# A change to a kernel

A Trainium2 kernel in raw Bass. Each change is traced through the code before it is run; then its result is given, and at the end why.

## The inputs

From the reference program:

~~~python
D_MODEL = 1024
BATCH = 1
SEQ = 512
DEPTH = 1
D_MIX = D_MODEL
EPS = 1e-6
GLA_HEADS = 4
GLA_DK = D_MODEL // 32
GLA_DV = D_MODEL // 16
GLA_QK = GLA_HEADS * GLA_DK
GLA_W = GLA_HEADS * GLA_DV
GLA_RANK = 16
GLA_TAU = 16.0
GLA_CHUNK = 64
FNET_GROUPS = 4
FNET_DG = D_MODEL // 16
FNET_W = FNET_GROUPS * FNET_DG
MLA_HEADS = 8
MLA_NOPE = D_MODEL // 16
MLA_ROPE = D_MODEL // 32
MLA_V = D_MODEL // 16
MLA_Q_RANK = D_MODEL // 4
MLA_KV_RANK = D_MODEL // 8
MLA_W = MLA_HEADS * MLA_V
ROPE_THETA = 10000.0
Q_BLOCK = 128
IN_SPLITS = (GLA_QK, GLA_QK, GLA_W, GLA_W, GLA_RANK, GLA_RANK, FNET_W, MLA_Q_RANK, MLA_KV_RANK, MLA_ROPE)
IN_WIDTH = GLA_QK * 2 + GLA_W * 2 + GLA_RANK * 2 + FNET_W + MLA_Q_RANK + MLA_KV_RANK + MLA_ROPE
N_GROUPS = 4
EXPERTS_PER_GROUP = 8
N_EXPERTS = N_GROUPS * EXPERTS_PER_GROUP
TOP_K = 2
D_EXPERT = D_MODEL // 4
kernel_name = "hybrid_gla_fnet_mla_hmoe_encoder"
~~~

The reference program's inputs, by name, type and shape:

~~~text
x: float32 [1, 512, 1024]
positions: int32 [1, 512]
norm1_g: float32 [1, 1024]
w_in: float32 [1, 1024, 1472]
gla_wa_f: float32 [1, 16, 128]
gla_ba_f: float32 [1, 128]
gla_wa_b: float32 [1, 16, 128]
gla_ba_b: float32 [1, 128]
gla_norm_g: float32 [1, 64]
fnet_w: float32 [1, 4, 64, 64]
mla_q_norm_g: float32 [1, 256]
mla_w_uq: float32 [1, 256, 768]
mla_kv_norm_g: float32 [1, 128]
mla_w_ukv: float32 [1, 128, 1024]
w_out: float32 [1, 1024, 1024]
norm2_g: float32 [1, 1024]
moe_w_rg: float32 [1, 1024, 4]
moe_b_rg: float32 [1, 4]
moe_w_re: float32 [1, 1024, 32]
moe_b_re: float32 [1, 32]
moe_w_gate: float32 [1, 32, 1024, 256]
moe_w_up: float32 [1, 32, 1024, 256]
moe_w_down: float32 [1, 32, 256, 1024]
final_norm_g: float32 [1024]
~~~

## The kernel

This version passes the check below. Parts that the changes do not touch are left out, as marked.

~~~python
from contextlib import ExitStack
import numpy as np
import concourse.bass as bass
from concourse import mybir
F32 = mybir.dt.float32
I32 = mybir.dt.int32
ALU = mybir.AluOpType
ACT = mybir.ActivationFunctionType
AX = mybir.AxisListType.X
P = 128
D = 1024
S = 512
T = S // P
C = D // P
EPS = 1e-6
GQ, GK, GV, GG, GA, FU, CQ, CKV, KR, W_IN = 0, 128, 256, 512, 768, 800, 1056, 1312, 1440, 1472
GH, GDK, GDV, TAU, CHUNK = 4, 32, 64, 16.0, 64
NCH = S // CHUNK
FREQ = S // 2 + 1
MH, NOPE, ROPE, MV = 8, 64, 32, 64
QD = NOPE + ROPE
HALF = ROPE // 2
NG, EPG, NE, DE = 4, 8, 32, 256
BLOCK = 64
RING = 4
FIRST = RING + 3
GATHERED = tuple(range(2, NE // 2))
OVB = S // BLOCK
STACK, ONE_UP, SMALL = 65, 65 + NG + NE, 65 + NG + NE + BLOCK
EMPTY = 4096.0
NBIG = -1.0e30
MAGIC = 12582912.0
TWO_PI_PARTS = (6.28125, 0.0019350051879882812, 3.019916e-07, -1.9551e-11)
def psum_plan():
    plan, fills, frees = {}, [0] * 8, [0] * 8
    def use(key, bank, readers=1, fill=1):
        fills[bank] += fill
        before = frees[bank]
        frees[bank] += readers
        plan[key] = (bank, fills[bank], before, frees[bank])
    turn = [0]
    def ring(key, readers=1):
        use(key, turn[0] % 8, readers)
        turn[0] += 1
# ... lines 45 to 79 left out
    for t in range(T):
        for d in range(2):
            ring(("att", t, d))
    for h in range(MH):
        ring(("qT", h))
    for t in range(T):
        ring(("o", t))
    for kind, i in attention_order():
        if kind == "S":
            use(("S", i), i % 3)
        elif kind == "mT":
            use(("mT", i), (3, 4, 5, 7)[i])
        elif kind == "PT":
            use(("PT", i), 3 + i % 3)
        elif i % 4 == 0:
            use(("O", i // 4), 6 + i // 4 % 2, fill=0)
    turn[0] = 0
    def late(key):
        use(key, 2 + turn[0] % 6)
        turn[0] += 1
    for step in OUT_ORDER:
        if step[0] == "T":
            late(("x2T", step[1], 0))
            late(("x2T", step[1], 1))
        elif step[0] not in ("pick", "norm"):
            late(step)
    late("count")
    late("listT")
    return plan, fills, frees
OUT_ORDER = [("out", 0, 0), ("out", 0, 1), ("out", 1, 0), ("T", 0), ("norm", 0), ("out", 1, 1), ("Lf", 0),
             ("out", 2, 0), ("L", 0), ("T", 1), ("norm", 1), ("out", 2, 1), ("Lf", 1), ("pos", 0), ("T", 2), ("norm", 2),
             ("L", 1), ("out", 3, 0), ("pos", 1), ("Lf", 2), ("L", 2), ("out", 3, 1), ("pos", 2), ("T", 3), ("pick", 0),
             ("Lf", 3), ("norm", 3), ("L", 3), ("pick", 1), ("pick", 2), ("pos", 3), ("pick", 3)]
def attention_order():
    steps = []
    for i in range(T * MH + 5):
        if i < T * MH:
            steps.append(("S", i))
        if i == 2:
            steps += [("mT", c) for c in range(4)]
        if i >= 6 and i % 2 == 0:
            steps.append(("AV", (i - 6) // 2))
        if 0 <= i - 3 < T * MH:
            steps.append(("PT", i - 3))
    return steps
def picked(pair):
    return pair not in GATHERED
def picks(pair):
    return sum(picked(q) for q in range(pair + 1))
def shape_constants():
    k = np.arange(S)
    ang = 2.0 * np.pi * ((k[:, None] * k[None, :]) % S) / S
    dft = np.stack([np.cos(ang), np.sin(ang)])[:, :, 0:FREQ] / np.sqrt(S)
    k = np.arange(64)
    ang = 2.0 * np.pi * ((k[:, None] * k[None, :]) % 64) / 64
    chan = np.zeros((P, 2, P))
    for g in range(2):
# ... lines 137 to 153 left out
    rank = np.tile(np.arange(NE) - 100.0, (P, 1))
    return {"c_rank": rank.astype(f), "c_ident": np.eye(P, dtype=f), "c_dft": dft.astype(f), "c_chan": chan.astype(f),
            "c_mask": mask.astype(np.int32), "c_tri": tri.astype(f), "c_small": small.astype(f)}
def encoder_kernel(nc, d, out):
    ctx = ExitStack()
    with ctx:
        def sb(name, shape, dt=F32):
            return ctx.enter_context(nc.sbuf_tensor(name, shape, dt))
        def sem(name):
            return ctx.enter_context(nc.semaphore(name))
        PLAN, FILLS, FREES = psum_plan()
        x_v = d["x"].rearrange("b (t p) n -> p (b t) n", p=P)
        out_v = out.rearrange("b (t p) n -> p (b t) n", p=P)
        w_in_v = d["w_in"][0].rearrange("(p c) n -> p c n", c=C)
        w_out_v = d["w_out"][0].rearrange("(c p) n -> p c n", c=C)
        w_gate_v = d["moe_w_gate"][0].rearrange("e (p c) n -> e p (c n)", c=C)
        w_up_v = d["moe_w_up"][0].rearrange("e (p c) n -> e p (c n)", c=C)
        w_down_v = d["moe_w_down"][0].rearrange("e (c p) n -> e p c n", c=2)
        x2_d = nc.dram_tensor("x2_scratch", (S, D), F32, kind="Internal").ap()
        list_d = nc.dram_tensor("list_scratch", (NE * S, 1), F32, kind="Internal").ap()
        y_d = nc.dram_tensor("y_scratch", (2 * S, D), F32, kind="Internal").ap()
        xres_d = nc.dram_tensor("xres_scratch", (S, D), F32, kind="Internal").ap()
        x2_rows = x2_d.rearrange("t (h n) -> (t h) n", h=2)
        y_rows = y_d.rearrange("t (h n) -> (t h) n", h=2)
        X = sb("X", [P, T, D])
        MIX = sb("MIX", [P, T, D])
        XT = sb("XT", [P, C * S])
        WO = sb("WO", [P, C * D])
        EW = sb("EW", [P, RING, 3, C * DE])
        G = sb("G", [P, 5632])
# ... lines 184 to 201 left out
        sidx = sb("sidx", [P, NE], I32)
        dest = sb("dest", [P, T, 2], I32)
        nmax = sb("nmax", [P, 1], I32)
        def view(region, start, shape):
            n = 1
            for s in shape:
                n *= s
            ap = region[:, start:start + n]
            if len(shape) == 1:
                return ap
            names = "abcd"[:len(shape)]
            return ap.rearrange(f"p ({' '.join(names)}) -> p {' '.join(names)}",
                                **{k: s for k, s in zip(names[1:], shape[1:])})
        xnT = view(XT, 0, (C, S))
        att = view(XT, 0, (T, GH, P))
        kend_tok = view(XT, 2048, (2, T, P))
        state = view(XT, 3072, (2, NCH, GDV))
        wof = WO[:, :]
        dft = view(WO, 0, (2, T, FREQ))
        AB = view(WO, 4096, (2, 2, S))
        gexp = view(WO, 6144, (2, 2, S))
        q_diag = view(WO, 0, (2, T, GH, P))
        state_diag = view(WO, 4096, (2, NCH, GH, GDV))
        osq = view(XT, 2048, (T, GH * GDV))
        w_out_sb = view(WO, 0, (C, D))
        ew01 = EW[:, 0:2].rearrange("p r w n -> p (r w n)")
        ew23 = EW[:, 2:4].rearrange("p r w n -> p (r w n)")
        w_in_sb = view(ew01, 0, (C, W_IN))
        qT = view(ew01, 0, (MH, S))
        kT = view(ew01, 4096, (MH, S))
        V = view(ew01, 8192, (T, MH * MV))
        fw = view(ew01, 10240, (2, P))
        chan = view(ew01, 10496, (2, P))
        fM = view(ew01, 10752, (2, 2, P))
        rtmp = view(ew01, 11264, (4, MH, HALF))
        ucq = view(ew23, 0, (T, 512))
        vg = view(ew23, 2048, (T, 512))
        ckr = view(ew23, 4096, (T, 160))
        krp = view(ew23, 4736, (T, QD))
        w_uq = view(ew23, 5120, (2, MH * QD))
        w_ukv = view(ew23, 6656, (MH, NOPE + MV))
        cqT = view(ew23, 7680, (2, S))
        ckvT = view(ew23, 8704, (S,))
        qs = view(ew23, 9216, (T, MH, QD))
        qg = view(G, 0, (S,))
        kg = view(G, 512, (S,))
        la = view(G, 1024, (2, S))
        cum = view(G, 2048, (2, S))
        qdec = view(G, 3072, (2, S))
# ... lines 251 to 272 left out
        dec = sb("dec", [P, 2, NCH])
        xeT = view(WO, 6144, (2, C, P))
        sel = view(G, 4608, (2, T, 2, BLOCK))
        sel0 = view(G, 2560, (T, 2, BLOCK))
        Y = view(G, 2560, (2, 512))
# ... lines 278 to 281 left out
        xg = [G[:, 2048:2560], G[:, 4608:5120]]
        gu_at = [EW[:, s, 0:2].rearrange("p w n -> p (w n)") for s in range(RING)]
        gu_at += [WO[:, 0:2 * C * DE], XT[:, 0:2 * C * DE], X[:, :, :].rearrange("p t n -> p (t n)")]
        dn_at = [EW[:, s, 2] for s in range(RING)] + [WO[:, 2 * C * DE:3 * C * DE], G[:, 0:C * DE],
                                                      MIX[:, 0:2, :].rearrange("p t n -> p (t n)")]
        lg = view(G, 0, (T, NG + NE))
# ... lines 288 to 300 left out
        banks = [ctx.enter_context(nc.psum_tensor(f"bank{b}", [P, 512], F32)) for b in range(8)]
# ... lines 302 to 311 left out
        wout_landed = sem("wout_landed")
# ... lines 313 to 319 left out
        squares_ready = sem("squares_ready")
# ... lines 321 to 348 left out
        SQ2, SQ3 = T + 2 * T + GH, 3 * T + 2 * T + GH
# ... lines 350 to 397 left out
        out_stored = sem("out_stored")
        def open_bank(key):
            b, _, before, _ = PLAN[key]
            if before:
                nc.tensor.wait_ge(bank_free[b], before)
            return banks[b]
        def close_bank(ins, key):
            ins.then_inc(bank_full[PLAN[key][0]], 1)
        def filled(eng, key):
            b, full, _, _ = PLAN[key]
            eng.wait_ge(bank_full[b], full)
            return banks[b]
        def free_bank(ins, key):
            ins.then_inc(bank_free[PLAN[key][0]], 1)
        def drained(eng, key):
            b, _, _, after = PLAN[key]
            eng.wait_ge(bank_free[b], after)
        def linker(eng, chain):
            count = [0]
            def link(ins):
                count[0] += 1
                ins.then_inc(chain, 1)
                eng.wait_ge(chain, count[0])
            return link
        N_CONSTS = 13
        block = ctx.enter_context(nc.Block())
        @block.sync
        def _(sp):
# ... lines 426 to 447 left out
                             (tri[:, :, :], d["c_tri"]),
                             (rank[:, :], d["c_rank"]),
                             (wr[:, :, 0:NG], d["moe_w_rg"][0].rearrange("(p c) n -> p c n", c=C)),
                             (wr[:, :, NG:NG + NE], d["moe_w_re"][0].rearrange("(p c) n -> p c n", c=C)),
                             (rbias[:, 0:NG], d["moe_b_rg"][0].partition_broadcast(P)),
                             (rbias[:, NG:], d["moe_b_re"][0].partition_broadcast(P))):
                sp.dma_start(dst, src).then_inc(consts_landed, 16)
            sp.dma_start(w_uq, d["mla_w_uq"][0].rearrange("(p c) n -> p c n", c=2)).then_inc(mla_w_landed, 16)
            sp.dma_start(w_ukv.rearrange("p a b -> p (a b)"), d["mla_w_ukv"][0]).then_inc(mla_w_landed, 16)
            for i in range(2):
                sp.dma_start(dft[:, i], d["c_dft"][i].rearrange("(t p) n -> p t n", p=P)).then_inc(dft_landed, 16)
            sp.wait_ge(fill_ready, 1)
            sp.dma_start(list_d.rearrange("(p n) o -> p (n o)", p=P), lfill[:, :]).then_inc(list_filled, 16)
            sp.wait_ge(fnetw_zero, 1)
            for g in range(4):
                r = slice(64 * (g % 2), 64 * (g % 2) + 64)
                sp.dma_start(fw[r, g // 2, r], d["fnet_w"][0, g]).then_inc(fnet_landed, 16)
            sp.dma_start(chan, d["c_chan"]).then_inc(fnet_landed, 16)
            drained(sp, "krT")
            for h in range(1, MH):
                sp.dma_start(kT[NOPE:QD, h, :], kT[NOPE:QD, 0, :]).then_inc(krope_copied, 16)
            drained(sp, ("fy", T - 1))
            sp.wait_ge(gla_out, 1)
            sp.dma_start(g2b, d["norm2_g"][0].partition_broadcast(P)).then_inc(g2_landed, 16)
            sp.dma_start(w_out_sb[:, 0:C // 2], w_out_v[:, 0:C // 2]).then_inc(wout_landed, 16)
            sp.dma_start(w_out_sb[:, C // 2:], w_out_v[:, C // 2:]).then_inc(wout_landed, 16)
            def load_gate_up(place, e):
                one = isinstance(e, int)
                for w, src in enumerate((w_gate_v, w_up_v)):
                    sp.dma_start(gu_at[place][:, w * C * DE:(w + 1) * C * DE],
                                 src[e] if one else src[e].rearrange("e p n -> p (e n)")).then_inc(gu_landed[place], 16)
            def load_down(place, e):
                one = isinstance(e, int)
                sp.dma_start(dn_at[place].rearrange("p (c n) -> p c n", c=2),
                             w_down_v[e] if one else w_down_v[e].rearrange("e p c n -> p (e c) n")).then_inc(dn_landed[place], 16)
            for h in range(MH):
                drained(sp, ("qT", h))
            for s in (2, 3):
                load_gate_up(s, s)
                load_down(s, s)
            for t in range(T):
                drained(sp, ("O", t))
            for s in (0, 1):
                load_gate_up(s, s)
                load_down(s, s)
            for t in range(T):
                if t == T - 1:
                    for u in range(T):
                        for n in range(2):
                            drained(sp, ("out", u, n))
                    load_gate_up(RING, RING)
                    load_down(RING, RING)
                sp.wait_ge(x2_ready, t + 1)
                sp.dma_start(x2_d[t * P:(t + 1) * P, :], MIX[:, t, :]).then_inc(x2_stored, 16)
                sp.dma_start(xres_d[t * P:(t + 1) * P, :], X[:, t, :]).then_inc(x_spilled, 16)
            for t in range(T):
                drained(sp, ("Lf", t))
            load_gate_up(RING + 1, RING + 1)
            sp.wait_ge(x_spilled, 16 * T)
            load_gate_up(RING + 2, RING + 2)
            sp.wait_ge(nmax_ready, 1)
            load_down(RING + 1, RING + 1)
            sp.wait_ge(gu_full, 1)
            load_gate_up(0, FIRST)
            sp.wait_ge(gu_full, 2)
            load_gate_up(1, FIRST + 1)
            sp.wait_ge(xe_full, 4)
            sp.wait_ge(x2_stored, 16 * T)
            load_down(RING + 2, RING + 2)
            sp.wait_ge(y_full, 1)
            load_down(0, FIRST)
            for e in range(FIRST + 2, NE):
                sp.wait_ge(gu_full, e - FIRST + 1)
                load_gate_up(e % FIRST, e)
                sp.wait_ge(y_full, e - FIRST)
                load_down((e - 1) % FIRST, e - 1)
            sp.wait_ge(y_full, NE - FIRST)
            load_down((NE - 1) % FIRST, NE - 1)
            sp.wait_ge(gu_full, NE - FIRST + RING - 1)
            for t in range(T):
                sp.dma_start(X[:, t, :], xres_d[t * P:(t + 1) * P, :]).then_inc(x_back[t], 16)
# ... lines 529 to 552 left out
        def _(pe):
            pe.wait_ge(first_landed, 64)
            for t in range(T):
                pe.wait_ge(x_landed[t], 16)
                for c in range(C):
# ... lines 558 to 560 left out
                    if t == T - 1:
                        close_bank(mm, ("xT", c))
            def by_feature(key, col, width):
                ps = open_bank(key)
                for c in range(C):
                    mm = pe.matmul(ps[0:width, :], w_in_sb[:, c, col:col + width], xnT[:, c, :],
                                   start=(c == 0), stop=(c == C - 1))
                close_bank(mm, key)
            def by_token(key, t, col, width):
                ps = open_bank(key)
                for c in range(C):
                    mm = pe.matmul(ps[:, 0:width], xnT[:, c, t * P:(t + 1) * P], w_in_sb[:, c, col:col + width],
                                   start=(c == 0), stop=(c == C - 1))
                close_bank(mm, key)
# ... lines 575 to 693 left out
            for t in range(T):
# ... lines 695 to 700 left out
                for dd in range(2):
                    for u in range(2):
                        n = 2 * t + u
                        if n != (0 if dd == 0 else NCH - 1):
                            mm = pe.matmul(ps[CHUNK * u:CHUNK * (u + 1), 0:GH * GDV],
                                           qdec[:, dd, n * CHUNK:(n + 1) * CHUNK],
# ... lines 707 to 716 left out
            for kind, i in attention_order():
                if kind == "S":
                    ps = open_bank(("S", i))
                    tq, h = i // MH, i % MH
                    close_bank(pe.matmul(ps[:, :], qT[0:QD, h, tq * P:(tq + 1) * P], kT[0:QD, h, :],
                                         start=True, stop=True), ("S", i))
                elif kind == "mT":
                    if i == 0:
                        pe.wait_ge(gla_out, 1)
# ... lines 726 to 730 left out
                    close_bank(mm, ("mT", i))
                elif kind == "PT":
                    pe.wait_ge(norm_ready, i + 1)
                    ps = open_bank(("PT", i))
                    for kc in range(T):
                        mm = pe.transpose(ps[:, kc * P:(kc + 1) * P], probs[:, i % 4, kc * P:(kc + 1) * P], ident[:, :])
                    close_bank(mm, ("PT", i))
                else:
                    tq, hp = i // 4, i % 4
                    if hp == 0:
                        ps_o = open_bank(("O", tq))
                    drained(pe, ("PT", 2 * i))
                    drained(pe, ("PT", 2 * i + 1))
                    for kc in range(T):
                        for u in range(2):
                            h = 2 * hp + u
                            mm = pe.matmul(ps_o[MV * u:MV * (u + 1), hp * P:(hp + 1) * P],
                                           V[:, kc, h * MV:(h + 1) * MV],
                                           probsT[:, (2 * i + u) % 4, kc * P:(kc + 1) * P],
                                           start=(kc == 0), stop=(kc == T - 1))
                    mm.then_inc(av_done, 1)
            for t in range(T):
                drained(pe, ("O", t))
            for c in range(4):
                drained(pe, ("mT", c))
            pe.wait_ge(wout_landed, 32)
            pe.wait_ge(wr_scaled, 1)
            for step in OUT_ORDER:
                kind, t = step[0:2]
                if kind == "out":
                    n = step[2]
                    ps = open_bank(step)
                    for c in range(C):
                        mm = pe.matmul(ps[:, :], xnT[:, c, t * P:(t + 1) * P], w_out_sb[:, c, n * 512:(n + 1) * 512],
                                       start=(c == 0), stop=(c == C - 1))
                    close_bank(mm, step)
                elif kind == "T":
                    drained(pe, ("out", t, 0))
                    drained(pe, ("out", t, 1))
                    for q in range(2):
                        ps = open_bank(("x2T", t, q))
                        for j in range(4):
                            c = 4 * q + j
                            mm = pe.transpose(ps[:, j * P:(j + 1) * P], X[:, t, c:D:C], ident[:, :])
                        close_bank(mm, ("x2T", t, q))
                elif kind == "Lf":
                    drained(pe, ("x2T", t, 0))
                    drained(pe, ("x2T", t, 1))
                    ps = open_bank(step)
                    for c in range(C):
                        half = slice(64 * (c % 2), 64 * (c % 2) + 64)
                        mm = pe.matmul(ps[half, 0:P], wr[:, c, :], xnT[:, c, t * P:(t + 1) * P],
                                       start=(c < 2), stop=(c >= C - 2))
                    close_bank(mm, step)
                elif kind == "L":
                    drained(pe, ("Lf", t))
                    ps = open_bank(step)
                    close_bank(pe.matmul(ps[:, 0:NG + NE], lf[:, t % 2], small[:, STACK:ONE_UP], start=True, stop=True), step)
                elif kind == "pick":
                    pe.wait_ge(sel_ready, t + 1)
                    pe.wait_ge(x2_ready, t + 1)
# ... lines 792 to 794 left out
                    for c in range(C):
                        mm = pe.matmul(banks[c // 4][:, c % 4 * P:(c % 4 + 1) * P], MIX[:, t, c * P:(c + 1) * P],
                                       sel0[:, t].rearrange("p e s -> p (e s)"), start=(t == 0 and c % 4 == 0),
                                       stop=(t == T - 1 and c % 4 == 3), skip_group_check=True)
                        if t == T - 1 and c % 4 == 3:
                            mm.then_inc(xe_full, 1)
                elif kind == "pos":
                    pe.wait_ge(picks_ready, t + 1)
                    ps = open_bank(step)
                    for u in range(t + 1):
                        mm = pe.matmul(ps[:, 0:NE], tri[:, 1 if u < t else 0, :], mska[:, u, :],
                                       start=(u == 0), stop=(u == t))
                    close_bank(mm, step)
# ... lines 808 to 811 left out
            def select(half, buf):
                for j in range(4):
                    c = 4 * half + j
                    for t in range(T):
                        mm = pe.matmul(banks[half][:, j * P:(j + 1) * P], MIX[:, t, c * P:(c + 1) * P],
                                       sel[:, buf, t].rearrange("p e s -> p (e s)"), start=(t == 0), stop=(t == T - 1))
                return mm
            def tokens(buf, bank):
                for j in range(4):
                    mm = pe.transpose(banks[bank][:, j * P:(j + 1) * P], xg[buf][:, j * P:(j + 1) * P], ident[:, :])
                return mm
            def gate_up(place, par, buf):
                bank = banks[2 + par]
                wv = gu_at[place].rearrange("p (w c n) -> p w c n", w=2, c=C)
                for c in range(C):
                    for m in range(2):
                        mm = pe.matmul(bank[BLOCK * m:BLOCK * (m + 1), 0:2 * P].rearrange("p (w n) -> p w n", w=2),
                                       xeT[:, buf, c, par * BLOCK:(par + 1) * BLOCK],
                                       wv[:, :, c, m * P:(m + 1) * P], start=(c == 0), stop=(c == C - 1))
                return mm
            def transpose_h(par):
                return pe.transpose(banks[6 + par][:, 0:P], hg[:, par], ident[:, :])
            def down(place, par):
                bank = banks[4 + par]
                wv = dn_at[place].rearrange("p (c n) -> p c n", c=2)
                for m in range(2):
                    for q in range(2):
                        mm = pe.matmul(bank[BLOCK * q:BLOCK * (q + 1), :], hT[:, par, m, :],
                                       wv[:, m, q * 512:(q + 1) * 512], start=(m == 0), stop=(m == 1))
                return mm
            def expert(e, r, pick, turns, place, loads, prev, prev_loads):
                known = isinstance(e, int)
                par = r % 2
# ... lines 845 to 869 left out
            def last_down(e, place, loads, par):
                pe.wait_ge(dn_landed[place], loads * 16)
                pe.wait_ge(hT_ready, e + 1)
                if not (isinstance(e, int) and e < 2):
                    pe.wait_ge(y_ready, e - 1)
                down(place, par).then_inc(y_full, 1)
            def place(e):
                return e % FIRST, e // FIRST + 1
            def known_expert(e):
                nxt = e // 2 + 1
                expert(e, e % 4, picked(nxt), picks(nxt) + T - 1 if picked(nxt) else nxt + 1 - picks(nxt), *place(e), *place(e - 1))
# ... lines 881 to 902 left out
        def _(act):
            link = linker(act, act_chain)
            norms = [0]
            def root_guess(dst, src):
                norms[0] += 1
                act.wait_ge(var_ready, norms[0])
                link(act.activation(dst, src, ACT.Ln))
                act.activation(dst, dst, ACT.Exp, scale=-0.5).then_inc(guess_ready, 1)
            act.preload_act_table_set("natural_log_exp_and_others")
            def square_x(t):
                act.wait_ge(x_landed[t], 16)
                act.activation(junk, X[:, t, :], ACT.Square, accum_out=stat[:, t:t + 1]).then_inc(squares_ready, 1)
                act.wait_ge(squares_ready, t + 1)
            square_x(0)
            square_x(1)
# ... lines 918 to 928 left out
            def copy_ckr(t):
                ps = filled(act, ("ckr", t))
                free_bank(act.activation(ckr[:, t, :], ps[:, 0:160], ACT.Copy, scale=stat[:, 8 + t:9 + t]), ("ckr", t))
                drained(act, ("ckr", t))
                act.activation(squares_out[:, 0:128], ckr[:, t, 0:128], ACT.Square, accum_out=stat[:, 20 + t:21 + t]).then_inc(squares_ready, 1)
                act.wait_ge(squares_ready, T + 2 * t + 1)
                drained(act, ("ucq", t))
                act.activation(squares_out, ucq[:, t, 256:512], ACT.Square, accum_out=stat[:, 16 + t:17 + t]).then_inc(squares_ready, 1)
                act.wait_ge(squares_ready, T + 2 * t + 2)
            act.wait_ge(rstd_ready, T)
            copy_ckr(0)
# ... lines 940 to 974 left out
            for i in (0, 2):
                ps = filled(act, ("AB", i))
                act.activation(AB[:, i // 2, i % 2, FREQ:], ps[:, S - FREQ:0:-1], ACT.Copy,
                               scale=1.0 if i < 2 else -1.0)
                free_bank(act.activation(AB[:, i // 2, i % 2, 0:FREQ], ps[:, 0:FREQ], ACT.Copy), ("AB", i))
            ps = filled(act, "M")
# ... lines 981 to 992 left out
            for dd in range(2):
                drained(act, ("kv", dd, 0))
                drained(act, ("kv", dd, 1))
                ns = slice(1, NCH) if dd == 0 else slice(0, NCH - 1)
                for h in range(GH):
                    rows = slice(GDK * h, GDK * (h + 1))
# ... lines 999 to 1003 left out
            for t in range(T):
                ps = filled(act, ("o", t))
                act.activation(osq[:, t], ps[:, 0:GH * GDV], ACT.Square).then_inc(squares_ready, 1)
            root_guess(rgla[:, 1], rgla[:, 0])
            for i in range(T * MH + 3):
                if i < T * MH:
                    ps = filled(act, ("S", i))
                    act.wait_ge(neg_max, i + 1)
                    if i >= 4:
                        act.wait_ge(bank_full[PLAN[("PT", i - 4)][0]], PLAN[("PT", i - 4)][1])
                    free_bank(act.activation(probs[:, i % 4], ps[:, :], ACT.Exp, bias=nm[:, i:i + 1],
                                             accum_out=rs[:, i:i + 1]), ("S", i))
                if i == 2:
                    for c in range(0, 4, 2):
                        ps = filled(act, ("mT", c))
                        free_bank(act.activation(xnT[:, c, :], ps[:, :], ACT.Copy), ("mT", c))
                j = i - 3
                if j >= 0:
                    ps = filled(act, ("PT", j))
                    if j >= 4:
                        act.wait_ge(av_done, (j - 4) // 2 + 1)
                    free_bank(act.activation(probsT[:, j % 4], ps[:, :], ACT.Copy), ("PT", j))
            for step in OUT_ORDER:
                kind, t = step[0:2]
                if kind == "out":
                    n = step[2]
                    drained(act, step)
                    act.activation(sqj[:, n * 512:(n + 1) * 512], X[:, t, n * 512:(n + 1) * 512], ACT.Square,
                                   scale=float(D) ** -0.5, accum_out=rn2[:, t, 4 * n:4 * n + 1]).then_inc(squares_ready, 1)
                    act.wait_ge(squares_ready, SQ2 + 2 * t + n + 1)
                elif kind == "norm":
                    root_guess(rn2[:, t, 2:3], rn2[:, t, 1:2])
                elif kind == "T":
                    for q in range(1 if t == T - 1 else 2):
                        ps = filled(act, ("x2T", t, q))
                        free_bank(act.activation(xnT[:, 4 * q:4 * q + 4, t * P:(t + 1) * P],
                                                 ps[:, :].rearrange("p (c n) -> p c n", c=4), ACT.Copy), ("x2T", t, q))
                elif kind == "Lf":
                    ps = filled(act, step)
                    if t >= 2:
                        act.wait_ge(bank_full[PLAN[("L", t - 2)][0]], PLAN[("L", t - 2)][1])
                    free_bank(act.activation(lf[:, t % 2], ps[:, 0:P], ACT.Copy), step)
                elif kind == "pos":
                    act.wait_ge(logit_ready, 2 * t + 1)
                    act.activation(rt[:, t, 1, 0:NG], lg[:, t, 0:NG], ACT.Exp, bias=rt[:, t, 0, 3:4],
                                   accum_out=rt[:, t, 0, 0:1]).then_inc(rexp_ready, 1)
                    act.wait_ge(logit_ready, 2 * t + 2)
                    act.activation(rt[:, t, 0, 4:5], rt[:, t, 0, 5:6], ACT.Exp).then_inc(rexp_ready, 1)
            act.preload_act_table_set("silu_and_others")
            def expert(e, slot):
                act.wait_ge(gu_full, e + 1)
                if not (isinstance(e, int) and e < 2):
                    act.wait_ge(hg_ready, e - 1)
                act.activation(hs[:, slot % 2], banks[2 + slot % 2][:, 0:P], ACT.Silu).then_inc(silu_done, 1)
            def copy_gathered(buf, par):
                return act.activation(xeT[:, buf, :, par * BLOCK:(par + 1) * BLOCK].rearrange("p (h j) s -> p h j s", h=2),
                                      banks[par][:, :].rearrange("p (j h s) -> p h j s", j=4, h=2), ACT.Copy)
            def copy_tokens(k, half, buf, pick):
                act.wait_ge(xe_full, k + 1)
                if pick:
                    ins = act.activation(xeT[:, buf, 4 * half:4 * half + 4],
                                         banks[half][:, :].rearrange("p (j s) -> p j s", j=4), ACT.Copy)
                else:
                    ins = copy_gathered(buf, half)
                ins.then_inc(xe_ready, 1)
            for half in range(2):
                copy_tokens(half, half, 0, True)
            def step(e, s, pick):
                expert(e, s)
                if not (isinstance(e, int) and e >= NE - 2):
                    copy_tokens(e + 2, s % 2, 1 - s // 2, pick)
            expert(0, 0)
            act.wait_ge(scattered, 16 * 2 * T)
# ... lines 1077 to 1079 left out
            copy_tokens(2, 0, 1, True)
            for e in range(1, 2 * RING):
                step(e, e % RING, picked(e // 2 + 1))
            with act.Fori(2, NE // RING - 1) as i:
                for s in range(RING):
                    step(i * RING + s, s, False)
            for e in range(NE - RING, NE):
                step(e, e % RING, picked(e // 2 + 1))
            act.wait_ge(nmax_ready, 1)
            act.wait_ge(y_ready, NE)
            with act.If(act.value_load(nmax[0:1, 0:1]) > BLOCK):
                with act.Fori(0, NE * OVB) as n:
                    act.wait_ge(ov_xt, n + 1)
                    copy_gathered(0, 0).then_inc(ov_xc, 1)
                    act.wait_ge(ov_gu, n + 1)
                    act.activation(hs[:, 0], banks[2][:, 0:P], ACT.Silu).then_inc(ov_silu, 1)
            act.preload_act_table_set("natural_log_exp_and_others")
            for t in range(T):
                act.wait_ge(x3_ready, t + 1)
                act.activation(sqj, X[:, t, :], ACT.Square, accum_out=stat[:, 48 + t:49 + t]).then_inc(squares_ready, 1)
                act.wait_ge(squares_ready, SQ3 + t + 1)
                root_guess(stat[:, 56 + t:57 + t], stat[:, 52 + t:53 + t])
        @block.vector
        def _(dve):
            link = linker(dve, dve_chain)
            norms = [0]
            def variance(dst, ss, n):
                dve.tensor_scalar(dst, ss, 1.0 / n, EPS, ALU.mult, ALU.add).then_inc(var_ready, 1)
                norms[0] += 1
            def refine(guess, var, tmp, count=None):
                dve.wait_ge(guess_ready, count or norms[0])
                link(dve.tensor_tensor(tmp, guess, guess, ALU.mult))
                link(dve.scalar_tensor_tensor(tmp, tmp, -0.5, var, ALU.mult, ALU.mult))
                link(dve.scalar_tensor_tensor(guess, tmp, 1.5, guess, ALU.add, ALU.mult))
# ... lines 1114 to 1126 left out
            for c in range(1, C, 2):
                ps = filled(dve, ("xT", c))
                free_bank(dve.tensor_scalar(xnT[:, c, :], ps[:, :], gain1[:, c:c + 1], None, ALU.mult), ("xT", c))
            dve.wait_ge(squares_ready, T)
            variance(stat[:, 4:8], stat[:, 0:4], D)
            dve.wait_ge(var_ready, norms[0])
# ... lines 1133 to 1145 left out
            def copy_ucq(t):
                ps = filled(dve, ("ucq", t))
                free_bank(dve.tensor_scalar(ucq[:, t, :], ps[:, :], stat[:, 8 + t:9 + t], None, ALU.mult), ("ucq", t))
# ... lines 1149 to 1182 left out
            copy_ucq(3)
            dve.wait_ge(squares_ready, T + 8)
            link(dve.tensor_scalar(stat[:, 24:28], stat[:, 16:20], 1.0 / 256, EPS, ALU.mult, ALU.add))
            variance(stat[:, 28:32], stat[:, 20:24], 128)
# ... lines 1187 to 1245 left out
            for t in range(T):
                dve.wait_ge(squares_ready, T + 8 + t + 1)
                link(dve.tensor_reduce(rgla[:, 3, t * GH:(t + 1) * GH], osq[:, t].rearrange("p (h v) -> p h v", h=GH),
                                       AX, ALU.add))
# ... lines 1250 to 1258 left out
            def normalise(i):
                drained(dve, ("S", i))
                link(dve.reciprocal(ri[:, i:i + 1], rs[:, i:i + 1]))
                dve.tensor_scalar(probs[:, i % 4], probs[:, i % 4], ri[:, i:i + 1], None, ALU.mult).then_inc(norm_ready, 1)
            for i in range(T * MH + 6):
# ... lines 1264 to 1268 left out
                if i == 2:
                    for c in range(1, 4, 2):
                        ps = filled(dve, ("mT", c))
                        free_bank(dve.tensor_copy(xnT[:, c, :], ps[:, :]), ("mT", c))
                tq = (i - 13) // MH
                if i >= 13 and (i - 13) % MH == 0:
                    ps = banks[PLAN[("O", tq)][0]]
                    dve.wait_ge(av_done, (tq + 1) * 4)
                    free_bank(dve.tensor_copy(xnT[:, 4:8, tq * P:(tq + 1) * P],
                                              ps[:, :].rearrange("p (c n) -> p c n", c=4)), ("O", tq))
            def first_max(vals, k, t, r, onehot, m):
                link(dve.tensor_reduce(m, vals, AX, ALU.max))
                a = rt[:, t, r, 0:k]
                b = rt[:, t, 0, 12:13]
                link(dve.scalar_tensor_tensor(a, vals, m, rank[:, 0:k], ALU.is_equal, ALU.mult))
                link(dve.tensor_reduce(b, a, AX, ALU.min))
                return dve.tensor_scalar(onehot, a, b, None, ALU.is_equal)
            def choose(first, buf):
                e = slice(first, first + 2) if isinstance(first, int) else bass.ds(first, 2)
                dve.tensor_tensor(sel[:, buf], pos1[:, :, e].unsqueeze(3).to_broadcast([P, T, 2, BLOCK]),
                                  small[:, ONE_UP:].unsqueeze(1).unsqueeze(1).to_broadcast([P, T, 2, BLOCK]),
                                  ALU.is_equal).then_inc(sel_ready, 1)
            for step in OUT_ORDER:
                kind, t = step[0:2]
                if kind == "out":
                    n = step[2]
                    ps = filled(dve, step)
                    xs = X[:, t, n * 512:(n + 1) * 512]
                    free_bank(dve.tensor_tensor(xs, ps[:, :], xs, ALU.add), step)
                elif kind == "norm":
                    drained(dve, ("out", t, 0))
                    drained(dve, ("out", t, 1))
                    dve.wait_ge(squares_ready, SQ2 + 2 * t + 2)
                    dve.tensor_scalar(rn2[:, t, 1:2], rn2[:, t, 0:1], rn2[:, t, 4:5], EPS, ALU.add, ALU.add).then_inc(var_ready, 1)
                    norms[0] += 1
                    dve.wait_ge(var_ready, norms[0])
                    refine(rn2[:, t, 2:3], rn2[:, t, 1:2], rn2[:, t, 3:4])
                    if t == 0:
                        for c in range(4):
                            drained(dve, ("mT", c))
                        dve.wait_ge(g2_landed, 16)
                    dve.scalar_tensor_tensor(MIX[:, t, :].rearrange("p (c q) -> p q c", c=C),
                                             X[:, t, :].rearrange("p (q c) -> p q c", c=C), rn2[:, t, 2:3],
                                             g2b[:, :].rearrange("p (q c) -> p q c", c=C),
                                             ALU.mult, ALU.mult).then_inc(x2_ready, 1)
                elif kind == "T":
                    if t == T - 1:
                        ps = filled(dve, ("x2T", t, 1))
                        free_bank(dve.tensor_copy(xnT[:, 4:8, t * P:(t + 1) * P],
                                                  ps[:, :].rearrange("p (c n) -> p c n", c=4)), ("x2T", t, 1))
                elif kind == "L":
                    ps = filled(dve, step)
                    free_bank(dve.scalar_tensor_tensor(lg[:, t, :], ps[:, 0:NG + NE], rn2[:, t, 2:3], rbias[:, :], ALU.mult, ALU.add), step)
                    drained(dve, step)
                    sc = rt[:, t, 0]
                    ohg, l32 = rt[:, t, 2, 0:NG], rt[:, t, 4]
                    dve.tensor_reduce(sc[:, 3:4], lg[:, t, 0:NG], AX, ALU.max, negate=True).then_inc(logit_ready, 1)
# ... lines 1326 to 1334 left out
                    dve.tensor_tensor(sc[:, 5:6], sc[:, 7:8], sc[:, 6:7], ALU.subtract).then_inc(logit_ready, 1)
                elif kind == "pos":
                    ps = filled(dve, step)
                    link(dve.scalar_tensor_tensor(pos1[:, t], ps[:, 0:NE], 1.0, mska[:, t], ALU.add, ALU.mult))
# ... lines 1339 to 1357 left out
            def gated(e, slot):
                dve.wait_ge(silu_done, e + 1)
                if not (isinstance(e, int) and e < 2):
                    dve.wait_ge(hT_full, e - 1)
                dve.tensor_tensor(hg[:, slot % 2], hs[:, slot % 2], banks[2 + slot % 2][:, P:2 * P],
                                  ALU.mult).then_inc(hg_ready, 1)
            def copy_h(e, slot):
                dve.wait_ge(hT_full, e + 1)
                if not (isinstance(e, int) and e < 2):
                    dve.wait_ge(y_full, e - 1)
                dve.tensor_copy(hT[:, slot % 2].rearrange("p m s -> p (m s)"),
                                banks[6 + slot % 2][:, 0:P]).then_inc(hT_ready, 1)
            def copy_y(e, turn2, slot):
                dve.wait_ge(y_full, e + 1)
                if not (isinstance(e, int) and e < 2):
                    dve.wait_ge(y_stored[slot % 2], turn2 * 16)
                dve.tensor_copy(Y[:, slot % 2], banks[4 + slot % 2][:, :]).then_inc(y_ready, 1)
            def step(e, turn, s):
                known = isinstance(e, int)
                gated(e, s)
                if not (known and e < 1):
                    copy_y(e - 1, turn * (RING // 2) + (s - 1) // 2, (s - 1) % RING)
                copy_h(e, s)
# ... lines 1381 to 1398 left out
            with dve.If(dve.value_load(nmax[0:1, 0:1]) > BLOCK):
                with dve.Fori(0, NE * OVB) as n:
# ... lines 1401 to 1406 left out
                    dve.wait_ge(ov_silu, n + 1)
                    dve.tensor_tensor(hg[:, 0], hs[:, 0], banks[2][:, P:2 * P], ALU.mult).then_inc(ov_hg, 1)
                    dve.wait_ge(ov_hT, n + 1)
                    dve.tensor_copy(hT[:, 0].rearrange("p m s -> p (m s)"), banks[6][:, 0:P]).then_inc(ov_hc, 1)
                    dve.wait_ge(ov_y, n + 2)
                    dve.tensor_copy(Y[:, 0], banks[4][:, :]).then_inc(ov_yc, 1)
            def mean_square(t):
                dve.wait_ge(squares_ready, SQ3 + t + 1)
                variance(stat[:, 52 + t:53 + t], stat[:, 48 + t:49 + t], D)
                dve.wait_ge(var_ready, norms[0])
            def root(t):
                dve.wait_ge(guess_ready, norms[0])
                guess, tmp = stat[:, 56 + t:57 + t], stat[:, 60 + t:61 + t]
                link(dve.tensor_tensor(tmp, guess, guess, ALU.mult))
                link(dve.scalar_tensor_tensor(tmp, tmp, -0.5, stat[:, 52 + t:53 + t], ALU.mult, ALU.mult))
                dve.scalar_tensor_tensor(guess, tmp, 1.5, guess, ALU.add, ALU.mult).then_inc(root_ready, 1)
            def finish(t):
                dve.wait_ge(root_ready, t + 1)
                dve.scalar_tensor_tensor(X[:, t, :], X[:, t, :], stat[:, 56 + t:57 + t], gfb,
                                         ALU.mult, ALU.mult).then_inc(out_ready, 1)
# ... lines 1427 to 1443 left out
        def _(pool):
            link = linker(pool, pool_chain)
            def hold():
                pool.tensor_tensor(held[:, 0:1], held[:, 1:2], held[:, 1:2], ALU.add).then_inc(held_done, 1)
# ... lines 1448 to 1459 left out
            def rotate(x1, x2, o1, o2, sin, cos, t1, t2, t3, t4):
                link(pool.tensor_tensor(t1, x1, cos, ALU.mult))
                link(pool.tensor_tensor(t2, x2, sin, ALU.mult))
                link(pool.tensor_tensor(t3, x1, sin, ALU.mult))
                link(pool.tensor_tensor(t4, x2, cos, ALU.mult))
                link(pool.tensor_tensor(o1, t1, t2, ALU.subtract))
                return pool.tensor_tensor(o2, t3, t4, ALU.add)
# ... lines 1467 to 1485 left out
            for i in range(4):
                drained(pool, ("AB", i))
            pool.memset(WO[:, 0:4096], 0.0).then_inc(diag_zero, 1)
            for t in range(T):
                drained(pool, ("fy", t))
            for dd in range(2):
                drained(pool, ("kendT", dd))
            pool.memset(WO[:, 4096:], 0.0).then_inc(diag_zero, 1)
            for t in range(T):
                drained(pool, ("o", t))
# ... lines 1496 to 1504 left out
            def scatter(e):
                pool.wait_ge(y_ready, e + 1)
                pool.indirect_dma_start(y_rows, bass.IndirectOffsetOnAxis(ap=sidx[:, e:e + 1], axis=0),
                                        Y[:, e % 2], None,
                                        bounds_check=4 * S - 1, oob_is_err=False).then_inc(y_stored[e % 2], 16)
            def gather(e):
                if e >= 2 * GATHERED[0] + 2:
                    pool.wait_ge(xe_full, e - 1)
                pool.indirect_dma_start(xg[e % 2], None, x2_rows,
                                        bass.IndirectOffsetOnAxis(ap=gidx[:, e:e + 1], axis=0),
                                        bounds_check=2 * S - 1, oob_is_err=False).then_inc(xg_landed[e % 2], 16)
# ... lines 1516 to 1545 left out
_INS = ["x", "positions", "norm1_g", "w_in", "gla_wa_f", "gla_ba_f", "gla_wa_b", "gla_ba_b", "gla_norm_g", "fnet_w",
        "mla_q_norm_g", "mla_w_uq", "mla_kv_norm_g", "mla_w_ukv", "w_out", "norm2_g", "moe_w_rg", "moe_b_rg",
        "moe_w_re", "moe_b_re", "moe_w_gate", "moe_w_up", "moe_w_down", "final_norm_g"]
def kernel(**inputs):
# ... lines 1550 to 1557 left out
    for name, a in given.items():
        arrays[f"in_{name}"] = a
        aps[name] = nc.dram_tensor(f"in_{name}", a.shape, _mybir.dt.from_np(a.dtype), kind="ExternalInput").ap()
    out = nc.dram_tensor("out_0", (1, S, D), F32, kind="ExternalOutput").ap()
# ... lines 1562 to 1564 left out
~~~

## The check

Each version is built for the chip and then run in the instruction-level simulator with its race detector on. The run must end, and the outputs must be finite and agree with the reference within bounds. A version can fail by a data race, a semaphore race, a deadlock, NaN or inf, wrong values, a read of memory that it has not written, or a refusal by the build. The simulator fills memory that was never written with NaN and refuses most reads of bytes that still belong to an earlier tile.

## Change 1, to the kernel above

~~~diff
--- before.py
+++ after.py
@@ -101,15 +101,19 @@
         if step[0] == "T":
             late(("x2T", step[1], 0))
             late(("x2T", step[1], 1))
-        elif step[0] not in ("pick", "norm"):
+        elif step[0] == "begin":
+            late(("out",) + step[1:])
+        elif step[0] not in ("pick", "norm") and step[1:] not in BEGUN:
             late(step)
     late("count")
     late("listT")
     return plan, fills, frees
-OUT_ORDER = [("out", 0, 0), ("out", 0, 1), ("out", 1, 0), ("T", 0), ("norm", 0), ("out", 1, 1), ("Lf", 0),
-             ("out", 2, 0), ("L", 0), ("T", 1), ("norm", 1), ("out", 2, 1), ("Lf", 1), ("pos", 0), ("T", 2), ("norm", 2),
-             ("L", 1), ("out", 3, 0), ("pos", 1), ("Lf", 2), ("L", 2), ("out", 3, 1), ("pos", 2), ("T", 3), ("pick", 0),
-             ("Lf", 3), ("norm", 3), ("L", 3), ("pick", 1), ("pick", 2), ("pos", 3), ("pick", 3)]
+OUT_ORDER = [("out", 0, 0), ("out", 1, 0), ("out", 2, 0), ("out", 3, 0), ("out", 0, 1), ("begin", 1, 1), ("T", 0),
+             ("norm", 0), ("out", 1, 1), ("Lf", 0), ("begin", 2, 1), ("L", 0), ("T", 1), ("norm", 1), ("out", 2, 1),
+             ("Lf", 1), ("pos", 0), ("begin", 3, 1), ("L", 1), ("T", 2), ("norm", 2), ("out", 3, 1), ("Lf", 2), ("T", 3),
+             ("L", 2), ("pos", 1), ("pick", 0), ("Lf", 3), ("norm", 3), ("L", 3), ("pick", 1), ("pos", 2), ("pick", 2),
+             ("pos", 3), ("pick", 3)]
+BEGUN = [step[1:] for step in OUT_ORDER if step[0] == "begin"]
 def attention_order():
     steps = []
     for i in range(T * MH + 5):
@@ -223,7 +227,7 @@
         q_diag = view(WO, 0, (2, T, GH, P))
         state_diag = view(WO, 4096, (2, NCH, GH, GDV))
         osq = view(XT, 2048, (T, GH * GDV))
-        w_out_sb = view(WO, 0, (C, D))
+        w_out_sb = view(WO, 0, (2, C, 512))
         ew01 = EW[:, 0:2].rearrange("p r w n -> p (r w n)")
         ew23 = EW[:, 2:4].rearrange("p r w n -> p (r w n)")
         w_in_sb = view(ew01, 0, (C, W_IN))
@@ -469,8 +473,8 @@
             drained(sp, ("fy", T - 1))
             sp.wait_ge(gla_out, 1)
             sp.dma_start(g2b, d["norm2_g"][0].partition_broadcast(P)).then_inc(g2_landed, 16)
-            sp.dma_start(w_out_sb[:, 0:C // 2], w_out_v[:, 0:C // 2]).then_inc(wout_landed, 16)
-            sp.dma_start(w_out_sb[:, C // 2:], w_out_v[:, C // 2:]).then_inc(wout_landed, 16)
+            for n in range(2):
+                sp.dma_start(w_out_sb[:, n], w_out_v[:, :, n * 512:(n + 1) * 512]).then_inc(wout_landed, 16)
             def load_gate_up(place, e):
                 one = isinstance(e, int)
                 for w, src in enumerate((w_gate_v, w_up_v)):
@@ -491,11 +495,11 @@
                 load_gate_up(s, s)
                 load_down(s, s)
             for t in range(T):
+                drained(sp, ("out", t, 0))
+            load_gate_up(RING, RING)
+            for t in range(T):
                 if t == T - 1:
-                    for u in range(T):
-                        for n in range(2):
-                            drained(sp, ("out", u, n))
-                    load_gate_up(RING, RING)
+                    drained(sp, ("out", t, 1))
                     load_down(RING, RING)
                 sp.wait_ge(x2_ready, t + 1)
                 sp.dma_start(x2_d[t * P:(t + 1) * P, :], MIX[:, t, :]).then_inc(x2_stored, 16)
@@ -757,13 +761,20 @@
             pe.wait_ge(wr_scaled, 1)
             for step in OUT_ORDER:
                 kind, t = step[0:2]
-                if kind == "out":
+                if kind in ("out", "begin"):
                     n = step[2]
-                    ps = open_bank(step)
-                    for c in range(C):
-                        mm = pe.matmul(ps[:, :], xnT[:, c, t * P:(t + 1) * P], w_out_sb[:, c, n * 512:(n + 1) * 512],
+                    key = ("out", t, n)
+                    if kind == "begin":
+                        ps, chunks = open_bank(key), range(0, 2)
+                    elif (t, n) in BEGUN:
+                        ps, chunks = banks[PLAN[key][0]], range(2, C)
+                    else:
+                        ps, chunks = open_bank(key), range(0, C)
+                    for c in chunks:
+                        mm = pe.matmul(ps[:, :], xnT[:, c, t * P:(t + 1) * P], w_out_sb[:, n, c, :],
                                        start=(c == 0), stop=(c == C - 1))
-                    close_bank(mm, step)
+                    if kind == "out":
+                        close_bank(mm, key)
                 elif kind == "T":
                     drained(pe, ("out", t, 0))
                     drained(pe, ("out", t, 1))
~~~

### Trace

1. The diff, hunk by hunk.
 - `psum_plan`: a "begin" step allocates the key `("out", t, n)`, and the later "out" step of a begun pair allocates nothing. This touches banks 2 to 7 and the counts of `bank_full` and `bank_free`.
 - `OUT_ORDER`: all four n=0 halves come first, then `("out",0,1)`, with three "begin" steps. `BEGUN` = (1,1), (2,1), (3,1).
 - `w_out_sb`: the shape goes from (C, D) to (2, C, 512) over the same 8192 columns of `WO`.
 - SP weight load: one DMA per n, `wout_landed` still reaching 32.
 - SP expert load: gate/up of place 4 goes out after the `("out",t,0)` drains, down of place 4 after `("out",3,1)`.
 - PE: chunks 0..1 run in "begin", chunks 2..7 in "out", and only "out" closes the bank.

2. Bank plan. `late` uses 2 + turn % 6. The turns are: out00 b2, out10 b3, out20 b4, out30 b5, out01 b6, out11 b7, x2T00 b2, x2T01 b3, Lf0 b4, out21 b5, L0 b6, x2T10 b7, x2T11 b2, Lf1 b3, pos0 b4, out31 b5, L1 b6, x2T20 b7, x2T21 b2, Lf2 b3, x2T30 b4, x2T31 b5, L2 b6, pos1 b7, Lf3 b2, L3 b3, pos2 b4, pos3 b5, count b6, listT b7. Could a bank be reused while a begun group is still open? Bank 7 is next taken by x2T10, after the "out",1,1 step. Bank 5 is next taken by out31 after "out",2,1, then by x2T31 after "out",3,1. PE closes each group before it opens the next key there, so the order of fills matches the plan. `step[1:] not in BEGUN` compares (0,) or (1,0) for the other keys, so none of them is dropped.

3. Accumulation. "begin" issues c=0 with `start=True` and then c=1, and "out" issues c=2..7 with `stop=(c == C - 1)`. Between them PE writes only other banks: for out11 these are x2T00 in b2 and x2T01 in b3. The Trainium skill's PSUM page says that a first matmul clears has_written over its own 2 KiB bank only. The partial sum in b7 survives. In the "out" step of a begun pair `ps` is `banks[PLAN[key][0]]`, the same bank.

4. Weight layout. n=0 fills WO columns 0..4095 and n=1 fills 4096..8191. The source `w_out_v[:, :, n*512:(n+1)*512]` has shape (P, 8, 512), as does `w_out_sb[:, n]`. PE reads `w_out_sb[:, n, c, :]`, which is [P, 512], the same values as before. Both DMAs add 16, and PE waits for 32.

5. Early expert load. `gu_at[4]` is WO[0:4096], exactly the n=0 half, and SP waits for all four `("out",t,0)` drains. `dn_at[4]` is WO[4096:6144], inside the n=1 half. Its only wait of that kind is the drain of `("out",3,1)`. This is the last n=1 group on PE, whose matmuls complete in program order by the TensorE page, so earlier n=1 reads have finished too. `drained(sp, ("out", t, 1))` with t=3 names that key.

6. `xnT` reuse. T0 leads to writes of the token-0 columns of every chunk. PE waits for both out(0,·) drains before the transposes, and begun groups read other token tiles. Tile 1 is overwritten after out11. No clash appears.

7. Consumers of the order. ACT and DVE walk `OUT_ORDER` too and have no printed branch for "begin"; lines 1339 to 1357 are left out, and nothing is claimed about them. ACT's branch for "out" was not edited. It increments `squares_ready` once and then runs `act.wait_ge(squares_ready, SQ2 + 2 * t + n + 1)`. Does that number still match the position in the order?

8. The base. SQ2 = 4 + 8 + 4 = 16. Printed increments: `square_x` 4, `copy_ckr` 2 per tile = 8, `osq` 4, a total of 16. DVE's waits `T + 8` = 12 and `T + 8 + t + 1` = 13..16 fit this. SQ3 = 12 + 8 + 4 = 24 = 16 + 8, so exactly eight "out" squares lie between them and no unseen increment is accounted for.

9. ACT by hand. Old order 00, 01, 10, 11, 20, 21, 30, 31: the k-th square reaches 16 + k and the wait is 16 + 2t + n + 1 = 16 + k, always met. New order:
 - out(0,0): count 17, wait 17, passes.
 - out(1,0): count 18, wait 16 + 2 + 0 + 1 = 19.
 The next increment would come from out(2,0) on ACT itself, behind this wait. All visible increments of `squares_ready` are on ACT. ACT waits for ever.
 For comparison, out(2,0) would have count 19 against 21 and out(3,0) count 20 against 23. The last, out(3,1), would be met at 24.

10. What stops with it. DVE adds out00, out10, out20, out30, out01 without ACT. At `norm` 0 it waits for SQ2 + 2 = 18. The square of out(1,0) supplies that 18, while the square of out(0,1), which writes `rn2[:, 0, 4:5]`, has not run. So DVE's `tensor_scalar` reads a statistic that ACT never wrote: a second fault from the same count. Whether those bytes hold NaN depends on the allocation or an initial value of `rn2`, which is left out. DVE then enters `refine` and waits on `guess_ready`, which only ACT's `root_guess` raises, so DVE halts too. PE halts at `("Lf", 0)`, which drains `("x2T", 0, 0)`, a bank that ACT would free. SP halts on `x2_ready` >= 1.

11. Remaining places. ACT's `pos` waits on `logit_ready` 2t+1 and 2t+2. L2 now precedes pos1, which only raises the count earlier; the DVE lines between the two increments are left out. Lf2 needs L0 filled and Lf3 needs L1 filled, and both come earlier in the new order.

12. Weighing. The bank plan, split accumulation, weight layout and early loads hold. The certain fault is ACT's wait for 19 with the count at 18 in its second "out" step, on every schedule, and it sets in before DVE's `norm` 0. The read of the unwritten `rn2` column follows it; it could be reported earlier as NaN or an unwritten read if the simulator objects there, but that rests on unseen lines. The forecast is a hang.

Verdict before the run: it deadlocks (chance of passing: 2 in 100).

### Result

The version deadlocked.

~~~text
DeadlockException: Deadlock detected!
simulate(): machine quiescent with 8 timeline(s) still parked — deadlock:
  Core 0: ACT waits for an instruction of its own.
  The program has branches, so an instruction said to be still to come may never run.
  Core 0: ACT is stuck at I-3197 (EventSemaphore, just before kernel.py:1042): squares_ready (Sem137) is 18 and must be >= 19. ACT I-3198 (Activation, kernel.py:1042) would add 1, but comes 1 instruction after this wait, on the same engine; 9 more instructions would add to it.
  Core 0: SP is stuck at I-141 (DMACopy, kernel.py:505): x2_ready (Sem167) is 0 and must be >= 1. DVE I-3917 (TensorScalarPtr, kernel.py:1321) would add 1, but comes 6 instructions after I-3906, where DVE is stuck; 3 more instructions would add to it.
  Core 0: PL is stuck at I-4586 (RegisterMove, just before kernel.py:1512): dest_ready (Sem173) is 0 and must be >= 1. DVE I-3981 (TensorCopy, kernel.py:1358) would add 1, but comes 40 instructions after I-3906, where DVE is stuck; 3 more instructions would add to it.
  Core 0: DVE is stuck at I-3906 (TensorTensor, kernel.py:1122): guess_ready (Sem139) is 3 and must be >= 4. ACT I-3213 (Activation, kernel.py:921) would add 1, but comes 10 instructions after I-3197, where ACT is stuck; 7 more instructions would add to it.
  Core 0: PE is stuck at I-1413 (EventSemaphore, just before kernel.py:793): bank_free2 (Sem110) is 21 and must be >= 22. ACT I-3207 (Activation, kernel.py:1050) would add 1, but comes 7 instructions after I-3
~~~

## Trying a fix

Steps 9 and 10 found it: ACT parked at `squares_ready` 18, needing 19, is the `("out", 1, 0)` wait; DVE's `guess_ready` 3 of 4 follows. Both positional counts, ACT's and `norm`'s, must follow the new order: (t, n) is square `T * n + t + 1`.

~~~diff
--- before.py
+++ after.py
@@ -1042,5 +1042,5 @@
                     act.activation(sqj[:, n * 512:(n + 1) * 512], X[:, t, n * 512:(n + 1) * 512], ACT.Square,
                                    scale=float(D) ** -0.5, accum_out=rn2[:, t, 4 * n:4 * n + 1]).then_inc(squares_ready, 1)
-                    act.wait_ge(squares_ready, SQ2 + 2 * t + n + 1)
+                    act.wait_ge(squares_ready, SQ2 + T * n + t + 1)
                 elif kind == "norm":
                     root_guess(rn2[:, t, 2:3], rn2[:, t, 1:2])
@@ -1310,5 +1310,5 @@
                     drained(dve, ("out", t, 0))
                     drained(dve, ("out", t, 1))
-                    dve.wait_ge(squares_ready, SQ2 + 2 * t + 2)
+                    dve.wait_ge(squares_ready, SQ2 + T + t + 1)
                     dve.tensor_scalar(rn2[:, t, 1:2], rn2[:, t, 0:1], rn2[:, t, 4:5], EPS, ALU.add, ALU.add).then_inc(var_ready, 1)
                     norms[0] += 1
~~~

ACT's eight waits become 17 to 24 in the order in which the squares run, and `norm` t waits for 21 + t, which covers both columns of `rn2` that it adds. `SQ3` stays 24. The remaining risk is a fault hidden by the hang: left-out DVE lines with `L` 2 ahead of `pos` 1, or the early loads into `WO`. The printed waits show neither, so a pass is likely. Chance of passing: 88 in 100.

The patched version passed the check.

The run confirms the cure: ACT's waits of 17 to 24 and `norm`'s 21 + t pass together; neither hunk was tried alone, and the patched version was not run on a chip. No order beyond the need is added, and no part of the change is given up. Both formulas still spell out one order, all n=0 before n=1, so a move that changes the order of the "out" steps among themselves would need them mended again.

## Why change 1 failed

A count wait must name at least the running count at the increment it stands for, in the order in which the increments are issued, and no more than can be reached by increments that do not themselves come behind the wait; the rule comes from the code and the message. The first kernel kept it because its "out" steps came as 00, 01, 10, 11 and so on, where `2 * t + n` is the position. A chip would hang too, since ACT's wait precedes the only increments that could meet it (not run).

The trace in hindsight. The trace's forecast of a hang was right, and step 9 decided it with the reported pair of counts. Step 8's base is borne out: the ten increments still to come would take the count from 18 to 28, which is SQ3 = 24 plus the four final squares. Step 10's chain matches the DVE, PE and SP reports. Its second fault, a `norm` 0 admitted before the (0,1) square, is removed in the patched version. DVE did get past that wait in the failing run, yet no NaN or unwritten read was reported, and the initial content of `rn2` is left out, so that doubt stays open. The pass supports steps 2 to 6 in the simulator only. Steps 7 and 11 set the left-out DVE lines aside.

To carry over. When a step order list is rearranged, recompute each wait threshold that stands for one of its steps, such as one derived from `2 * t + n`, against the running count of increments in the new order, on every engine, also one that does not walk the list. Check both for a threshold that needs increments lying behind the wait itself, which hangs, and for one too low, which can admit a read before its write.
